# A change to a kernel

A Trainium2 kernel in raw Bass. Each change is traced through the code before it is run; then its result is given, and at the end why.

## The inputs

From the reference program:

~~~python
D_MODEL = 2048
BATCH = 1
SEQ = 256
DEPTH = 1
Q_BLOCK = 128
SWA_HEADS = 8
SWA_KV_HEADS = 2
SWA_HEAD_DIM = 64
SWA_WINDOW = 128
SB_HEADS = 4
SB_HEAD_DIM = 128
NSA_HEADS = 8
NSA_KV_HEADS = 2
NSA_HEAD_DIM = 64
CMP_BLOCK = 32
CMP_STRIDE = 16
CMP_HIDDEN = 256
SEL_BLOCK = 64
SEL_TOPK = 8
NSA_WINDOW = 512
D_FF = -(-8 * D_MODEL // (3 * 256)) * 256
NEG = -1e30
SEL_FORCE = 1e9
RMS_EPS = 1e-6
IN_SPLITS = (
    SWA_HEADS * SWA_HEAD_DIM, SWA_KV_HEADS * SWA_HEAD_DIM, SWA_KV_HEADS * SWA_HEAD_DIM,
    SB_HEADS * SB_HEAD_DIM, SB_HEADS * SB_HEAD_DIM, SB_HEADS * SB_HEAD_DIM,
    NSA_HEADS * NSA_HEAD_DIM,
    NSA_KV_HEADS * NSA_HEAD_DIM, NSA_KV_HEADS * NSA_HEAD_DIM,
    NSA_KV_HEADS * NSA_HEAD_DIM, NSA_KV_HEADS * NSA_HEAD_DIM,
    NSA_KV_HEADS * NSA_HEAD_DIM, NSA_KV_HEADS * NSA_HEAD_DIM,
    3 * NSA_HEADS,
    3 * D_MODEL,
)
N_IN = sum(IN_SPLITS)
kernel_name = "hybrid_swa_stickbreak_nsa_block"
_drawn_inputs = setup_inputs
def setup_inputs(seed: int = 0) -> dict:
    key = jax.random.key(seed)
    ks = jax.random.split(key, 20)
    f32 = jnp.float32
    def nrm(k, shape, fan_in):
        return jax.random.normal(k, shape, f32) * (fan_in ** -0.5)
    def gain(k, shape):
        return 1.0 + 0.02 * jax.random.normal(k, shape, f32)
    cmp_in = CMP_BLOCK * NSA_HEAD_DIM
    w_a = SWA_HEADS * SWA_HEAD_DIM
    w_b = SB_HEADS * SB_HEAD_DIM
    w_c = NSA_HEADS * NSA_HEAD_DIM
    return {
        "x": jax.random.normal(ks[0], (BATCH, SEQ, D_MODEL), f32),
        "norm_mix": gain(ks[1], (DEPTH, D_MODEL)),
        "w_in": nrm(ks[2], (DEPTH, D_MODEL, N_IN), D_MODEL),
        "swa_sinks": 0.5 * jax.random.normal(ks[3], (DEPTH, SWA_HEADS), f32),
        "cmp_pe_k": 0.1 * jax.random.normal(ks[4], (DEPTH, CMP_BLOCK, NSA_HEAD_DIM), f32),
        "cmp_w1_k": nrm(ks[5], (DEPTH, cmp_in, CMP_HIDDEN), cmp_in),
        "cmp_w2_k": nrm(ks[6], (DEPTH, CMP_HIDDEN, NSA_HEAD_DIM), CMP_HIDDEN),
        "cmp_pe_v": 0.1 * jax.random.normal(ks[7], (DEPTH, CMP_BLOCK, NSA_HEAD_DIM), f32),
        "cmp_w1_v": nrm(ks[8], (DEPTH, cmp_in, CMP_HIDDEN), cmp_in),
        "cmp_w2_v": nrm(ks[9], (DEPTH, CMP_HIDDEN, NSA_HEAD_DIM), CMP_HIDDEN),
        "w_branch_swa": nrm(ks[10], (DEPTH, w_a, D_MODEL), w_a),
        "w_branch_sb": nrm(ks[11], (DEPTH, w_b, D_MODEL), w_b),
        "w_branch_nsa": nrm(ks[12], (DEPTH, w_c, D_MODEL), w_c),
        "w_out": nrm(ks[13], (DEPTH, D_MODEL, D_MODEL), D_MODEL),
        "norm_ffn": gain(ks[14], (DEPTH, D_MODEL)),
        "w_gate": nrm(ks[15], (DEPTH, D_MODEL, D_FF), D_MODEL),
        "w_up": nrm(ks[16], (DEPTH, D_MODEL, D_FF), D_MODEL),
        "w_down": nrm(ks[17], (DEPTH, D_FF, D_MODEL), D_FF),
        "norm_final": gain(ks[18], (D_MODEL,)),
    }
def setup_inputs(seed=0):
    import zlib
    import numpy as np
    out = dict(_drawn_inputs(seed))
    spreads = {}
    factors = {'norm_mix': 4.566,
     'swa_sinks': 21.219,
     'cmp_pe_k': 8.0,
     'cmp_pe_v': 2.958,
     'norm_ffn': 4.038,
     'norm_final': 8.078}
    for name, (base, spread) in spreads.items():
        noise = np.random.default_rng([zlib.crc32(name.encode()), seed]).standard_normal(out[name].shape)
        drawn = base * np.exp(spread * noise) if base else spread * noise
        out[name] = jnp.asarray(drawn.astype(out[name].dtype))
    for name, factor in factors.items():
        out[name] = (out[name] * factor).astype(out[name].dtype)
    return out
~~~

## The kernel

This version passes the check below. Parts that the changes do not touch are left out, as marked.

~~~python
from contextlib import ExitStack
import concourse.bass as bass
from concourse import mybir
F32 = mybir.dt.float32
F32R = mybir.dt.float32r
ALU = mybir.AluOpType
ACT = mybir.ActivationFunctionType
AX_X = mybir.AxisListType.X
P = 128
TT = 2
S = TT * P
D = 2048
KD = D // P
W = 512
NC_D = D // W
# ... lines 16 to 19 left out
HEADS = 8
PAIRS = HEADS // 2
# ... lines 22 to 31 left out
QC, KCMP, VCMP, KSEL, VSEL, KWIN, VWIN = 2304, 2816, 2944, 3072, 3200, 3328, 3456
GC, NGC = 3584, 24
GATES = 3608
N_PROJ = GATES
WQ = 480
UK = 2
RING = 4
UPC = KD // UK
N_QKV = -(-N_PROJ // WQ)
U_MIX = N_QKV * UPC
U_OUT = U_MIX + 12 * UPC + 12 * 2
U_FFN = U_OUT + NC_D * UPC
LAG = 3
Q4 = W // 2
# ... lines 46 to 51 stand in the diff
X_PIECES = [(0, W // 2), (W // 2, W)] + [(_c * W, (_c + 1) * W) for _c in range(1, NC_D)]
GATE_COL = [GATES + 2 * D, GATES, GATES + D]
def mix_plan():
    plan, u = [], U_MIX
    for g in range(12):
        plan.append(("gate", g, u))
# ... lines 58 to 71 left out
def ffn_plan():
    plan = []
    for h, (a, b) in enumerate(HALVES):
        for i in range(a, b):
            g, up = ([(what, i, j) for j in range(UPC)] for what in ("gate", "up"))
            plan += g[0:5] if i == a else [last[4], g[0], g[1], g[2], last[5], last[6], last[7], g[3], g[4]]
            plan += [up[0], g[5], g[6], up[1], g[7], up[2], up[3]]
            last = up
        d = [[("down", (h, c), j) for j in range(2 * (b - a))] for c in range(NC_D)]
        plan += [d[0][0], last[4], d[0][1], last[5], d[0][2], last[6], last[7]] + d[0][3:] + d[1] + d[2] + d[3]
    return plan
FFN = ffn_plan()
# ... lines 84 to 89 stand in the diff
ACT_LO_AT = {v if i + 1 in (b for _, b in HALVES) else v + LAG: i for v, i in ACT_T_AT.items()}
KD_H = [2 * (b - a) for a, b in HALVES]
# ... lines 92 to 101 stand in the diff
for _q, (_k, _i, _u, _n) in enumerate(CHUNKS):
    for _j in range(_n):
        CHUNK_OF[_u + _j] = (_q, _j)
MLP_AT = [4, 6]
# ... lines 106 to 119 left out
PREP = [(0, "c", KCMP, 0), (1, "c", VCMP, 1), (2, "q", QC, 0), (3, "q", QC, 1), (4, "k", KSEL, 0), (5, "k", KWIN, 1),
# ... lines 121 to 151 left out
def build_layer(nc, x_in, norm_mix, w_in, sinks, pe_k, w1_k, w2_k, pe_v, w1_v, w2_v,
                w_br_a, w_br_b, w_br_c, w_out, norm_ffn, w_gate, w_up, w_down, norm_final, out):
    ctx = ExitStack()
    with ctx:
        top = [nc.sbuf_base + (MOVING - nc.sbuf_base) % LINE]
        def at(name, shape, offset, dt=F32):
            return nc.alloc_sbuf_tensor_at(name, [P] + shape, dt, offset=offset)
# ... lines 159 to 170 left out
        ident = place("identity", [P])
        gainT = place("gains_T", [4, KD])
        sumsq = place("sumsq", [TT, NC_D])
        stat = place("stat", [6, TT])
        rstd = place("rstd", [TT])
        sumsq_end = place("sumsq_of_last_columns", [1])
        X = place("x", [TT, D])
# ... lines 178 to 180 left out
        low = top[0]
# ... lines 182 to 188 left out
        mid = top[0]
# ... lines 190 to 213 left out
        h2T_hi = at("h2T_hi", [KD, S], mid, F32R)
        h2T_lo = at("h2T_lo", [KD, S], mid + 4 * KD * S, F32R)
        span = [low]
        def follow_on(name, shape, dt=F32):
# ... lines 218 to 220 left out
            t = at(name, shape, span[0], dt)
            span[0] += n
            assert span[0] <= mid, name
            return t
        actT_hi = follow_on("actT_hi", [KH, S], F32R)
        actT_lo = follow_on("actT_lo", [KH, S], F32R)
# ... lines 227 to 237 stand in the diff
        assert ext_at + 4 * 3 * 4 * Q4 <= nc.sbuf_top
        h_sb = at("h2_two_blocks", [2, 2, P], low + 8 * KD * S)
        h_sum = at("h2_sums", [2, 4, P], low + 8 * KD * S + 4 * 4 * P)
        gfin = at("norm_final", [D], mid)
        xs = X[:, :, :].rearrange("p t d -> p (t d)")
# ... lines 243 to 259 left out
        bank = [ctx.enter_context(nc.psum_tensor(f"bank{i}", [P, W], F32)) for i in range(8)]
        def sem(name):
            return ctx.enter_context(nc.semaphore(name))
# ... lines 263 to 266 left out
        unit_used = sem("unit_used")
        emptied = {"act": sem("emptied_by_act"), "dve": sem("emptied_by_dve")}
# ... lines 269 to 287 left out
        prep_done = sem("prep_done")
# ... lines 289 to 316 left out
        h_copied = sem("h2_blocks_copied")
        h_summed = sem("h2_summed")
        h_sum_hi = sem("h2_sums_hi_ready")
        h_sum_lo = sem("h2_sums_ready")
# ... lines 321 to 326 stand in the diff
        act_full = sem("act_rows_ready")
        aT_full = sem("actT_full")
        aT_hi = sem("actT_hi_ready")
        added = sem("result_added")
# ... lines 331 to 346 left out
        def blocks(w):
# ... lines 348 to 355 left out
        block = ctx.enter_context(nc.Block())
        @block.sync
        def _(sp):
# ... lines 359 to 411 left out
            for u in range(U_FFN, U_END):
                what, i, j = FFN[u - U_FFN]
                free(u - RING + 1)
                if what == "down":
                    k0 = 4 * HALVES[i[0]][0] + UK * j
# ... lines 417 to 419 left out
            for t in range(TT):
                for n in range(NC_D // 2):
                    for name, c in (("dve", DVE_OUT[t][n]), ("act", ACT_OUT[t][n])):
# ... lines 423 to 425 left out
                        sp.dma_start(out_b[:, t, c * W:(c + 1) * W], X[:, t, c * W:(c + 1) * W]).then_inc(stored, 16)
            sp.wait_ge(stored, 16 * TT * NC_D)
        @block.gpsimd
        def _(pool):
# ... lines 430 to 433 left out
            select(ident[:, :], [[-1, P]], 0, 1, ALU.not_equal, 1.0).then_inc(ident_ready, 1)
# ... lines 435 to 471 left out
            for n, w in enumerate((w1_k, w1_v)):
                for a in range(N_PIECE):
                    ks = slice(MLP_PIECE * a, MLP_PIECE * (a + 1))
# ... lines 475 to 481 stand in the diff
                last.then_inc(q_rows_ready, 1)
            for h in range(SB_HEADS):
                pool.wait_ge(z_sp, h + 1)
# ... lines 485 to 489 left out
                if h == SB_HEADS - 1:
                    pool.dma_start(X[:, :, :], x_b).then_inc(x_again, 16)
            pool.wait_ge(unit_used, AT["up", NC_F - 1, UPC - 1] + 1)
# ... lines 493 to 501 left out
        def _(pe):
# ... lines 503 to 517 left out
            def unit(u, lhs, q, j, n, width=W):
                pe.wait_ge(lo_ready, u + 1)
                m = products(u % RING, lhs, q % 2, j == 0, j == n - 1, UK * j, width)
                m.then_inc(unit_used, 1)
            def pair_free(q):
                if q >= 2:
                    how = evac_engine(q - 2)
                    pe.wait_ge(emptied[how], evac_count(q - 2))
            def straight(u):
# ... lines 527 to 532 left out
                if kind == "branch":
                    s = i // NC_D
                    pe.wait_ge(values_read, (CMP + 1, N_SOFT, N_SOFT + SB_HEADS)[s])
                    lhs = (yT_hi[:, s % 2, :, :], yT_lo[:, s % 2, :, :])
                elif kind == "out":
                    lhs = (hT_hi, hT_lo)
                    if i == 0:
                        pe.wait_ge(t_lo, UPC + j + 1)
                else:
                    lhs = (hT_hi, hT_lo)
# ... lines 543 to 551 left out
                dst = bank[7][HD * h:HD * (h + 1), :]
                pe.matmul(dst[:, S:2 * S], v[0], pT[:, i % 2, h, 0:S], start=True, stop=False)
                return pe.matmul(dst[:, S + P:2 * S], v[1], pT[:, i % 2, h, S:3 * P], start=False, stop=True)
            def mixer_step(k):
# ... lines 556 to 563 stand in the diff
                        pe.wait_ge(scores_sb, CMP + 1)
                    if p == 9:
                        pe.wait_ge(scores_sb, N_SOFT)
                    dst = bank[4 + b]
                    if what == "q":
                        if b == 0:
                            pe.wait_ge(q_rows_ready, 1 if col == QC else 2)
# ... lines 571 to 591 left out
                for n, at_slot in enumerate(MLP_AT):
                    if k == at_slot:
                        pe.wait_ge(prep_done, 2)
# ... lines 595 to 696 left out
            def follow(u):
                mixer_step(u - U_MIX)
                for m in range(NC_D):
                    if u == merge_T_at(m):
                        pe.wait_ge(emptied["dve"], evac_count(branch_q[2 * NC_D + m]))
# ... lines 702 to 708 left out
                    if u == out_T_at(m):
                        pe.wait_ge(emptied["dve"], evac_count(out_q[m]))
                        for g in range(2):
                            n = 2 * UPC + 2 * m + g
                            pe.wait_ge(t_lo, n - 1)
                            if m >= 1:
                                pe.wait_ge(h_summed, sum(j <= 2 * m + g - 2 for j in SEVEN))
                            transposes_of_rows(n, 4 + g, X[:, :, (4 * m + 2 * g) * P:(4 * m + 2 * g + 2) * P])
            def act_transposes(i):
                if i >= 1:
                    pe.wait_ge(aT_lo, 2 * i)
                for t in range(TT):
                    pe.wait_ge(act_full, i * TT + t + 1)
                    for g in range(2):
# ... lines 723 to 725 left out
                        if t == TT - 1:
                            m.then_inc(aT_full, 1)
            opened = set()
            def into(i, b, q, lhs, rhs, stop):
                l_hi, l_lo = lhs
                r_hi, r_lo = rhs
                dst = bank[b][:, q * Q4:(q + 1) * Q4]
                pe.matmul(dst, l_hi, r_hi, start=(i, b) not in opened, stop=False, skip_group_check=True)
                opened.add((i, b))
                pe.matmul(dst, l_hi, r_lo, start=False, stop=False, skip_group_check=True)
# ... lines 736 to 767 stand in the diff
                    if j == 0 and i == 0:
                        pair_free(Q_FFN)
                    elif j == 0 and half_of(i) != half_of(i - 1):
                        pe.wait_ge(added, TT * (NC_D - 1))
                    elif j == 0:
# ... lines 773 to 776 left out
                    products(u % RING, (h2T_hi, h2T_lo), 0, j == 0, j == UPC - 1, UK * j).then_inc(unit_used, 1)
                elif what == "up":
# ... lines 779 to 781 left out
                    elif j == 0:
                        pe.wait_ge(up_emptied, i)
                        if half_of(i) != half_of(i - 1):
                            pe.wait_ge(added, TT * NC_D)
                    pe.wait_ge(lo_ready, u + 1)
                    up_unit(u, i, j).then_inc(unit_used, 1)
                else:
                    h, c = i
                    n, done = KD_H[h], TT * (NC_D * h + c - 1)
                    if j == 0 and c == 0:
                        pe.wait_ge(silu_ready, HALVES[h][1])
                    elif j == 0 and c == 1:
# ... lines 794 to 804 stand in the diff
                n = KD_H[1]
                def finishing(t, halves):
                    for j in range(n - RING, n):
                        u = AT["down", LAST_DOWN, j]
                        if t == 0:
                            pe.wait_ge(lo_ready, u + 1)
                        m = products(u % RING, (actT_hi, actT_lo), LAST_DOWN[1] % 2, False, j == n - 1, UK * j,
                                     tiles=(t,), halves=halves, apart=True)
                        if t == TT - 1 and 1 in halves:
                            m.then_inc(unit_used, 1)
# ... lines 815 to 839 left out
            for u in range(UPC):
                if u == 0:
# ... lines 842 to 849 left out
                    first_pass(hT_hi, wlo, False).then_inc(unit_used, 1)
# ... lines 851 to 881 left out
        def _(act):
            def split(u):
                s = u % RING
                if u >= RING:
                    act.wait_ge(unit_used, u - RING + 1)
                if is_seven(u):
                    act.wait_ge(w_summed, N_SEVEN[u] + 1)
# ... lines 889 to 892 left out
                if is_seven(u):
                    n = N_SEVEN[u]
                    if n >= 2:
                        act.wait_ge(unit_used, SEVENS[n - 2] + 1)
                    act.activation(ext_hi[:, n % 2, :, :], t_sum[:, :, :], ACT.Copy).then_inc(ext_hi_ready, 1)
            def split_in_loop(u0, rounds, units, cols=W):
                s = u0 % RING
                act.wait_ge(raw_ready[s], rounds * 16 + landed(u0))
                act.wait_ge(unit_used, units + (u0 - RING + 1))
                act.activation(whi[:, s, :, 0:cols], raw[:, s, :, 0:cols], ACT.Copy).then_inc(hi_ready, 1)
            def hi_of_transposed(n, b, dst, gain):
                act.wait_ge(t_full, n + 1)
                src = bank[b][:, :].rearrange("p (k s) -> p k s", k=UK)
                if gain is None:
                    act.activation(dst, src, ACT.Copy).then_inc(t_hi, 1)
# ... lines 908 to 911 left out
            def square(t, c, junk, done):
                if done:
                    act.wait_ge(squares, done)
                act.activation(junk[:, :], X[:, t, c * W:(c + 1) * W], ACT.Square,
                               accum_out=sumsq[:, t, c:c + 1]).then_inc(squares, 1)
            def root(n, tiles=slice(0, TT)):
                act.wait_ge(mean_ready, n)
                act.activation(stat[:, 1, tiles], stat[:, 0, tiles], ACT.Sqrt).then_inc(root_ready, 1)
            def gate_silu(v, i):
                act.wait_ge(unit_used, v + 1)
# ... lines 922 to 925 left out
                for t in range(TT):
                    last = act.activation(silu[:, t, :], bank[t][:, :], ACT.Silu, scale=rstd[:, t:t + 1])
                last.then_inc(silu_ready, 1)
            def copy_products(v, i):
# ... lines 930 to 936 stand in the diff
                    b0 = 4 * (i - HALVES[half_of(i)][0]) + 2 * g
                    act.activation(actT_hi[:, b0:b0 + 2, :], bank[4 + g][:, :].rearrange("p (k s) -> p k s", k=UK),
                                   ACT.Copy).then_inc(aT_hi, 1)
            def copy_blocks(m, g):
                k0 = 4 * m + 2 * g
                act.wait_ge(t_full, 2 * UPC + 2 * m + g + 1)
                act.wait_ge(h_sum_hi, sum(j < 2 * m + g - 1 for j in SEVEN))
                act.activation(h_sb[:, g, 0, :], bank[4 + g][:, 0:P], ACT.Copy, scale=gainT[:, 1, k0:k0 + 1])
                act.activation(h_sb[:, g, 1, :], bank[4 + g][:, S + P:2 * S], ACT.Copy,
                               scale=gainT[:, 1, k0 + 1:k0 + 2]).then_inc(h_copied, 1)
            def hi_of_sums(n, g):
                act.wait_ge(h_summed, n + 1)
                act.activation(h2S_hi[:, n, :, :], h_sum[:, g, :, :], ACT.Copy).then_inc(h_sum_hi, 1)
            def follow(v):
                q, j = CHUNK_OF.get(v, (0, 0))
                kind, i, _, n = CHUNKS[q]
                if j == n - 1 and kind == "gate":
                    act.wait_ge(unit_used, v + 1)
                    act.wait_ge(rstd_ready, 1)
                    if i >= SIG:
                        act.wait_ge(emptied["dve"], evac_count(branch_q[i - SIG]))
                    for t in range(TT):
                        last = act.activation(sig[:, i % SIG, t, :], bank[2 * (q % 2) + t][:, :], ACT.Sigmoid,
                                              scale=rstd[:, t:t + 1])
                    last.then_inc(emptied["act"], 1)
                if v in GATE_END:
# ... lines 963 to 975 stand in the diff
                        for g in range(2):
                            hi_of_transposed(UPC + 2 * m + g, 4 + g, hT_hi[:, 4 * m + 2 * g:4 * m + 2 * g + 2, :], None)
                    if v == out_T_at(m):
                        for g in range(2):
                            k0 = 4 * m + 2 * g
                            if 2 * m + g in SEVEN:
# ... lines 982 to 990 left out
            def mixer_step(k):
                if k < 0:
                    return
                if k == NSA_GATES_SLOT:
                    act.wait_ge(emptied["dve"], N_QKV)
                    act.activation(gsig[:, :, :], proj[:, :, GC:GC + NGC], ACT.Sigmoid).then_inc(nsa_gates, 1)
                for n, at_slot in enumerate(MLP_AT):
                    if k == at_slot:
# ... lines 999 to 1001 left out
                        act.activation(hid[:, :], bank[6 + n][:, 0:MLP_W], ACT.Copy).then_inc(sums_read, 1)
# ... lines 1003 to 1030 left out
                if k in PROBS_T_AT:
                    i = PROBS_T_AT[k]
                    act.wait_ge(probsT_full, i + 1)
                    if soft(i)[0] == "cmp":
                        act.activation(pT[:, i % 2, 0, 0:S], bank[6][:, 0:S], ACT.Copy).then_inc(probsT, 1)
                    else:
                        act.activation(pT[:, i % 2, :, 0:P], bank[7][:, 0:S].rearrange("p (h s) -> p h s", h=2), ACT.Copy)
                        act.activation(pT[:, i % 2, :, P:3 * P], bank[6][:, :].rearrange("p (h s) -> p h s", h=2),
                                       ACT.Copy).then_inc(probsT, 1)
# ... lines 1040 to 1050 left out
            act.dma_start(raw[:, 0, :, 0:WQ], win_b[:, 0:UK, 0:WQ]).then_inc(raw_ready[0], 16)
            def gains(n, a):
                act.wait_ge(gains_full, n)
                src = bank[2][:, KD * a.start:KD * a.stop].rearrange("p (a k) -> p a k", k=KD)
                act.activation(gainT[:, a, :], src, ACT.Copy).then_inc(gains_ready, 1)
# ... lines 1056 to 1071 left out
            with act.Fori(0, (N_QKV - 2) // 2) as i:
                for j in range(2 * UPC):
                    split_in_loop(UPC + j, i * (2 * UPC // RING), i * (2 * UPC), WQ)
            for u in range(U_MIX - UPC, U_END + LAG):
                if u < U_END:
                    split(u)
# ... lines 1078 to 1083 stand in the diff
                act.wait_ge(gained, n + 1)
                piece = X[:, t, n * W:(n + 1) * W]
                act.activation(piece, piece, ACT.Copy, scale=rstd[:, t:t + 1]).then_inc(scaled["act"], 1)
            act.wait_ge(added, TT * (NC_D + c) + 1)
            square(0, c, bank[7], 2 * TT * NC_D + TT * c)
# ... lines 1089 to 1092 left out
            for h, total in enumerate((sumsq[:, 1, c:c + 1], sumsq_end[:, :])):
                act.wait_ge(added, TT * (NC_D + c) + 2 + h)
                act.wait_ge(squares, 2 * TT * NC_D + TT * c + 1 + h)
                act.activation(bank[7][:, 0:Q4], X[:, 1, c * W + h * Q4:c * W + (h + 1) * Q4], ACT.Square,
                               accum_out=total).then_inc(squares, 1)
# ... lines 1098 to 1103 left out
            act.dma_start(out_b[:, 1, n * W:(n + 1) * W], X[:, 1, n * W:(n + 1) * W]).then_inc(stored, 16)
        @block.vector
        def _(dve):
            def chain(ins):
                link(dve, "dve", ins)
            def split_unit(slot, count, cols=W):
                dve.wait_ge(hi_ready, count)
                lo, w, hi = (m[:, slot, :, 0:cols] for m in (wlo, raw, whi))
                dve.tensor_tensor(lo, w, hi.bitcast(F32), ALU.subtract).then_inc(lo_ready, 1)
            def sums_of_weights(u):
# ... lines 1114 to 1117 left out
                quarter = raw[:, u % RING, :, :].rearrange("p k (c n) -> p (k c) n", c=2)
# ... lines 1119 to 1121 left out
                dve.tensor_tensor(t_sum[:, 2, :], quarter[:, 2, :], quarter[:, 1, :], ALU.subtract).then_inc(w_summed, 1)
            def split(u):
# ... lines 1124 to 1126 left out
                if is_seven(u):
                    n = N_SEVEN[u]
                    dve.wait_ge(ext_hi_ready, n + 1)
                    dve.tensor_tensor(ext_lo[:, n % 2, :, :], t_sum[:, :, :], ext_hi[:, n % 2, :, :].bitcast(F32),
                                      ALU.subtract).then_inc(ext_ready, 1)
                if is_seven(u + 1) and is_seven(u):
                    sums_of_weights(u + 1)
            def sums_of_h2(m, g):
                k0 = 4 * m + 2 * g
                gain = [gainT[:, 1, k0 + k:k0 + k + 1] for k in range(UK)]
                dve.wait_ge(h_copied, SEVEN.index(2 * m + g) + 1)
                s1, s2, s3, s4 = (h_sum[:, g, r, :] for r in range(4))
# ... lines 1139 to 1142 left out
                dve.scalar_tensor_tensor(s4, bank[4 + g][:, S:S + P], gain[1], s2, ALU.mult,
                                         ALU.subtract).then_inc(h_summed, 1)
            def lo_of_sums(n, g):
                dve.wait_ge(h_sum_hi, n + 1)
                dve.tensor_tensor(h2S_lo[:, n, :, :], h_sum[:, g, :, :], h2S_hi[:, n, :, :].bitcast(F32),
                                  ALU.subtract).then_inc(h_sum_lo, 1)
            def up_rows(v, i):
                dve.wait_ge(unit_used, v + 1)
                dve.wait_ge(p_copied, i + 1)
                if i >= 1:
                    dve.wait_ge(aT_full, 2 * i)
                quarter = act_rows[:, :, :].rearrange("p t (c n) -> p (t c) n", c=2)
                two, three, seven = (bank[b][:, :].rearrange("p (q c) -> p q c", q=2) for b in (2, 3, 7))
                chain(dve.tensor_tensor(u_two[:, :], p_sb[:, 0, :], p_sb[:, 1, :], ALU.add))
                chain(dve.tensor_tensor(u_four[:, :, :], seven, u_two[:, :].unsqueeze(1).to_broadcast([P, 2, Q4]), ALU.add))
                dve.tensor_tensor(p_sb[:, 1, :], seven[:, 0, :], u_four[:, 1, :], ALU.add)
                chain(dve.tensor_tensor(quarter[:, 1:3, :], two, u_four[:, :, :], ALU.add))
                dve.tensor_tensor(quarter[:, 0:4:3, :], three, p_sb[:, :, :], ALU.add).then_inc(up_emptied, 1)
                dve.wait_ge(up_emptied, i + 1)
                dve.wait_ge(silu_ready, i + 1)
# ... lines 1163 to 1168 stand in the diff
                    b0 = 4 * (i - HALVES[half_of(i)][0]) + 2 * g
                    dve.tensor_tensor(actT_lo[:, b0:b0 + 2, :], bank[4 + g][:, :].rearrange("p (k s) -> p k s", k=UK),
                                      actT_hi[:, b0:b0 + 2, :].bitcast(F32), ALU.subtract).then_inc(aT_lo, 1)
            def add_down(v, h, c):
                cols = slice(c * W, (c + 1) * W)
                if (h, c) == LAST_DOWN:
                    dve.wait_ge(tile0_full, 1)
                    dve.tensor_tensor(X[:, 0, cols], bank[2 * (c % 2)][:, :], X[:, 0, cols], ALU.add).then_inc(added, 1)
                    norm(3, 3 * TT * NC_D - TT + 1, slice(0, 1))
                    scale_out(0)
                    for half, src in enumerate((bank[2 * (c % 2) + 1], bank[LAST_BANK])):
                        if half == 0:
                            dve.wait_ge(tile1_half_full, 1)
                        else:
                            dve.wait_ge(unit_used, v + 1)
                        piece = X[:, 1, c * W + half * Q4:c * W + (half + 1) * Q4]
                        dve.tensor_tensor(piece, src[:, 0:Q4], piece, ALU.add).then_inc(added, 1)
                    dve.wait_ge(squares, 3 * TT * NC_D)
                    chain(dve.tensor_reduce(out=stat[:, 2, 1:2], in_=sumsq[:, 1, :], axis=AX_X, op=ALU.add))
                    chain(dve.tensor_scalar(stat[:, 3, 1:2], stat[:, 2, 1:2], 1.0 / D, EPS, ALU.mult, ALU.add))
                    dve.wait_ge(squares, 3 * TT * NC_D + 1)
                    dve.scalar_tensor_tensor(stat[:, 0, 1:2], sumsq_end[:, :], 1.0 / D, stat[:, 3, 1:2],
# ... lines 1191 to 1196 stand in the diff
                    dve.tensor_tensor(X[:, t, cols], bank[2 * (c % 2) + t][:, :], X[:, t, cols], ALU.add).then_inc(added, 1)
            def scale_out(t):
                dve.wait_ge(rstd_ready, 3 + t)
                dve.wait_ge(gfin_ready, 16)
                for n in DVE_OUT[t]:
                    piece = X[:, t, n * W:(n + 1) * W]
# ... lines 1203 to 1209 left out
            def lo_of_transposed(n, b, lo, hi, gain):
                dve.wait_ge(t_hi, n + 1)
                src = bank[b][:, :].rearrange("p (k s) -> p k s", k=UK)
                if gain is None:
                    dve.tensor_tensor(lo, src, hi.bitcast(F32), ALU.subtract).then_inc(t_lo, 1)
# ... lines 1215 to 1219 left out
            def norm(n, done, tiles=slice(0, TT)):
                dve.wait_ge(squares, done)
                total, mean = (stat[:, r, tiles] for r in (2, 0))
                chain(dve.tensor_reduce(out=total, in_=sumsq[:, tiles, :], axis=AX_X, op=ALU.add))
                dve.tensor_scalar(mean, total, 1.0 / D, EPS, ALU.mult, ALU.add).then_inc(mean_ready, 1)
# ... lines 1225 to 1238 left out
            def empty_projection(pair, cols, w=WQ):
                for t in range(TT):
                    last = dve.tensor_scalar(proj[:, t, cols], bank[2 * pair + t][:, 0:w], rstd[:, t:t + 1], None, ALU.mult)
                last.then_inc(emptied["dve"], 1)
            def follow(v):
                q, j = CHUNK_OF.get(v, (0, 0))
                kind, i, _, n = CHUNKS[q]
                pair = q % 2
                if j == n - 1 and kind == "qkv":
                    dve.wait_ge(unit_used, v + 1)
                    empty_projection(pair, slice(i * WQ, min((i + 1) * WQ, N_PROJ)), width(v))
                if j == n - 1 and kind == "branch":
                    s, c = i // NC_D, i % NC_D
                    dve.wait_ge(unit_used, v + 1)
                    dve.wait_ge(emptied["act"], evac_count(gate_q[i]))
# ... lines 1254 to 1260 left out
                    last.then_inc(emptied["dve"], 1)
                if j == n - 1 and kind == "out":
                    dve.wait_ge(unit_used, v + 1)
                    dve.wait_ge(x_again, 16)
                    for t in range(TT):
                        last = dve.tensor_tensor(X[:, t, i * W:(i + 1) * W], bank[2 * pair + t][:, :],
                                                 X[:, t, i * W:(i + 1) * W], ALU.add)
                    last.then_inc(emptied["dve"], 1)
                if v in UP_END:
# ... lines 1270 to 1275 stand in the diff
                for m in range(NC_D):
                    for g in range(2):
                        k0 = 4 * m + 2 * g
                        if v == merge_T_at(m):
                            lo_of_transposed(UPC + 2 * m + g, 4 + g, hT_lo[:, k0:k0 + 2, :], hT_hi[:, k0:k0 + 2, :], None)
                        if v == out_T_at(m):
                            lo_of_transposed(2 * UPC + 2 * m + g, 4 + g, h2T_lo[:, k0:k0 + 2, :],
# ... lines 1283 to 1287 left out
            def prepare(p):
                _, what, col, b = PREP[p]
# ... lines 1290 to 1310 left out
                last.then_inc(prep_done, 1)
            def quadrant_sum():
                dve.wait_ge(ident_ready, 1)
                dve.tensor_reduce(out=fold[:, :], in_=ident[:, :].rearrange("p (q c) -> p c q", q=4), axis=AX_X,
                                  op=ALU.add).then_inc(fold_ready, 1)
# ... lines 1316 to 1345 left out
            def normalised(i):
                kind, pr = soft(i)
                dve.wait_ge(exps, i + 1)
                if kind == "cmp":
# ... lines 1350 to 1355 left out
                    gate = gsig[:, :, :].rearrange("p t (a r b) -> p t r a b", a=2, b=3)[:, :, :, :, 0]
# ... lines 1357 to 1367 left out
                else:
                    chain(dve.reciprocal(sm[:, 4, :, :], sm[:, 1, :, :]))
                    b = 1 if kind == "sel" else 2
                    gate = gsig[:, :, :].rearrange("p t (h b) -> p t h b", b=3)[:, :, pr:HEADS:PAIRS, b]
# ... lines 1372 to 1498 left out
~~~

## The check

Each version is built for the chip and then run in the instruction-level simulator with its race detector on. The run must end, and the outputs must be finite and agree with the reference within bounds. A version can fail by a data race, a semaphore race, a deadlock, NaN or inf, wrong values, a read of memory that it has not written, or a refusal by the build. The simulator fills memory that was never written with NaN and refuses most reads of bytes that still belong to an earlier tile.

## Change 1, to the kernel above

~~~diff
--- before.py
+++ after.py
@@ -46,6 +46,8 @@
 HALVES = ((0, 6), (6, NC_F))
 KH = 4 * max(b - a for a, b in HALVES)
 SEVEN = (0, 1, 2, 4, 5, 7)
+DOWN_SEVEN = ((1, 4, 6, 9), (1, 4, 7))
+DOWN_COLS = ((1, 2, 3), (1, 2))
 SIG = 6
 LINE = 512
 MOVING, STATIONARY = 128, 192
@@ -84,6 +86,7 @@
 U_END = U_FFN + len(FFN)
 AT = {entry: U_FFN + n for n, entry in enumerate(FFN)}
 GATE_END = {AT["gate", i, UPC - 1]: i for i in range(NC_F)}
+GATE_END_0 = AT["gate", 0, UPC - 1]
 UP_END = {AT["up", i, UPC - 1]: i for i in range(NC_F)}
 ACT_T_AT = {AT[("down", (h, 0), 5) if i == b - 1 else ("gate", i + 1, 5)]: i
             for h, (a, b) in enumerate(HALVES) for i in range(a, b)}
@@ -92,10 +95,23 @@
 DOWN_END = {AT["down", (h, c), KD_H[h] - 1]: (h, c) for h in range(2) for c in range(NC_D)}
 LAST_DOWN = (1, NC_D - 1)
 LAST_BANK = 6
+def by_sevens(h, c):
+    return c in DOWN_COLS[h]
+def folded(h, c):
+    return sum((g, b) <= (h, c) for g in range(2) for b in DOWN_COLS[g])
 def is_seven(u):
-    return U_FFN <= u < U_END and FFN[u - U_FFN][0] == "up" and FFN[u - U_FFN][2] in SEVEN
+    if not U_FFN <= u < U_END:
+        return False
+    what, i, j = FFN[u - U_FFN]
+    if what == "down":
+        return by_sevens(*i) and j in DOWN_SEVEN[i[0]]
+    return what == "up" and j in SEVEN
 SEVENS = [u for u in range(U_FFN, U_END) if is_seven(u)]
 N_SEVEN = {u: n for n, u in enumerate(SEVENS)}
+DOWN_MID = {AT["down", (h, c), DOWN_SEVEN[h][-1]]: (h, c) for h in range(2) for c in DOWN_COLS[h]}
+ACT_SUM_AT = {AT["down", (h, 0), 3 + 2 * n]: (h, n) for h in range(2) for n in range(len(DOWN_SEVEN[h]))}
+def act_sums(h, n):
+    return h * len(DOWN_SEVEN[0]) + n
 def half_of(i):
     return next(h for h, (a, b) in enumerate(HALVES) if a <= i < b)
 CHUNK_OF = {}
@@ -227,11 +243,15 @@
         silu = follow_on("silu", [TT, W])
         act_rows = follow_on("act_rows", [TT, W])
         p_sb = follow_on("products_1_6", [2, Q4])
+        a_sum = p_sb[:, :, :].rearrange("p q c -> p (q c)").rearrange("p (r s) -> p r s", r=4)
         u_two = follow_on("sum_1_6", [Q4])
         u_four = follow_on("sums_4_3", [2, Q4])
         t_sum = follow_on("weight_sums", [3, Q4])
         h2S_hi = follow_on("h2_sums_hi", [len(SEVEN), 4, P], F32R)
         h2S_lo = follow_on("h2_sums_lo", [len(SEVEN), 4, P], F32R)
+        assert span[0] + 2 * 2 * 16 * P <= mid
+        aS = [at("act_sums_%d" % n, [2, 4, P], span[0] + n * 32 * P if n < 2 else low + 8 * KH * S + (n - 2) * 32 * P, F32R)
+              for n in range(4)]
         ext_at = mid + 8 * KD * S + (MOVING - STATIONARY) % LINE
         ext_hi = at("weight_sums_hi", [2, 3, Q4], ext_at, F32R)
         ext_lo = at("weight_sums_lo", [2, 3, Q4], ext_at + 2 * 3 * 4 * Q4, F32R)
@@ -321,6 +341,11 @@
         w_summed = sem("weights_summed")
         ext_hi_ready = sem("weight_sums_hi_ready")
         ext_ready = sem("weight_sums_ready")
+        a_summed = sem("act_summed")
+        a_sum_hi = sem("act_sums_hi_ready")
+        a_sum_lo = sem("act_sums_ready")
+        down_copied = sem("down_products_copied")
+        down_folded = sem("down_products_folded")
         silu_ready = sem("silu_ready")
         p_copied = sem("products_copied")
         up_emptied = sem("up_banks_emptied")
@@ -475,7 +500,7 @@
                     pool.wait_ge(unit_used, UPC + 6 * (N_PIECE * n + a))
                     pool.dma_start(w1[n][:, ks, :], blocks(w)[:, ks, :]).then_inc(w1_ready[n], 16)
             for n, col in enumerate((QC, QA)):
-                pool.wait_ge(emptied["dve"], N_QKV) if n == 0 else pool.wait_ge(prep_done, 4)
+                pool.wait_ge(emptied["dve"], -(-KCMP // WQ)) if n == 0 else pool.wait_ge(prep_done, 4)
                 for t in range(TT):
                     heads = proj[:, t, col:col + HEADS * HD].rearrange("p (a r d) -> p r a d", a=2, r=PAIRS)
                     last = pool.tensor_copy(q_rows[:, t, :, :, :], heads)
@@ -556,8 +581,8 @@
                 if k in PREP_AT:
                     p = PREP_AT[k]
                     _, what, col, b = PREP[p]
-                    if p == 0:
-                        pe.wait_ge(emptied["dve"], N_QKV)
+                    if p in (0, 5):
+                        pe.wait_ge(emptied["dve"], -(-(col + P) // WQ))
                     if p >= 2:
                         pe.wait_ge(prep_done, p - 1)
                     if p == 6:
@@ -736,32 +761,48 @@
                 return pe.matmul(dst, l_lo, r_hi, start=False, stop=stop, skip_group_check=True)
             def quarters(u, k, c):
                 return tuple(m[:, u % RING, k, c * Q4:(c + 1) * Q4] for m in (whi, wlo))
-            def up_unit(u, i, j):
+            def block_unit(u, key, lhs, k0, sums, two, three, stop):
                 def block(k, t):
-                    return tuple(m[:, UK * j + k, t * P:(t + 1) * P] for m in (h2T_hi, h2T_lo))
-                stop = j == UPC - 1
+                    return tuple(m[:, k0 + k, t * P:(t + 1) * P] for m in lhs)
                 if not is_seven(u):
                     for k in range(UK):
-                        into(i, 3, 0, block(k, 0), quarters(u, k, 0), stop)
-                        into(i, 2, 0, block(k, 0), quarters(u, k, 1), stop)
-                        into(i, 2, 1, block(k, 1), quarters(u, k, 0), stop)
-                        m = into(i, 3, 1, block(k, 1), quarters(u, k, 1), stop)
+                        into(key, three, 0, block(k, 0), quarters(u, k, 0), stop)
+                        into(key, two, 0, block(k, 0), quarters(u, k, 1), stop)
+                        into(key, two, 1, block(k, 1), quarters(u, k, 0), stop)
+                        m = into(key, three, 1, block(k, 1), quarters(u, k, 1), stop)
                     return m
-                n, e = SEVEN.index(j), N_SEVEN[u] % 2
-                if i == 0:
-                    pe.wait_ge(h_sum_lo, n + 1)
+                e = N_SEVEN[u] % 2
                 def total(r):
-                    return tuple(m[:, n, r, :] for m in (h2S_hi, h2S_lo))
+                    return tuple(m[:, r, :] for m in sums)
                 def extra(r):
                     return tuple(m[:, e, r, :] for m in (ext_hi, ext_lo))
-                into(i, 6, 0, block(0, 0), quarters(u, 0, 0), True)
-                into(i, 3, 0, block(1, 0), quarters(u, 1, 0), stop)
-                into(i, 2, 0, total(3), quarters(u, 1, 1), stop)
-                into(i, 6, 1, total(1), quarters(u, 0, 1), True)
+                into(key, 6, 0, block(0, 0), quarters(u, 0, 0), True)
+                into(key, three, 0, block(1, 0), quarters(u, 1, 0), stop)
+                into(key, two, 0, total(3), quarters(u, 1, 1), stop)
+                into(key, 6, 1, total(1), quarters(u, 0, 1), True)
                 pe.wait_ge(ext_ready, N_SEVEN[u] + 1)
-                into(i, 7, 0, total(0), extra(0), True)
-                into(i, 7, 1, total(2), extra(1), True)
-                return into(i, 2, 1, block(1, 1), extra(2), stop)
+                into(key, 7, 0, total(0), extra(0), True)
+                into(key, 7, 1, total(2), extra(1), True)
+                return into(key, two, 1, block(1, 1), extra(2), stop)
+            def up_unit(u, i, j):
+                sums = None
+                if is_seven(u):
+                    n = SEVEN.index(j)
+                    if i == 0:
+                        pe.wait_ge(h_sum_lo, n + 1)
+                    sums = (h2S_hi[:, n, :, :], h2S_lo[:, n, :, :])
+                return block_unit(u, ("up", i), (h2T_hi, h2T_lo), UK * j, sums, 2, 3, j == UPC - 1)
+            def down_unit(u, h, c, j):
+                sums = None
+                if is_seven(u):
+                    n = DOWN_SEVEN[h].index(j)
+                    if c == DOWN_COLS[h][0]:
+                        pe.wait_ge(a_sum_lo, act_sums(h, n) + 1)
+                    elif n == 0:
+                        pe.wait_ge(down_folded, folded(h, c) - 1)
+                    sums = (aS[n][:, 0, :, :], aS[n][:, 1, :, :])
+                pair = 2 * (c % 2)
+                return block_unit(u, ("down", h, c), (actT_hi, actT_lo), UK * j, sums, pair, pair + 1, j == KD_H[h] - 1)
             def ffn_unit(u):
                 what, i, j = FFN[u - U_FFN]
                 if what == "gate":
@@ -794,11 +835,16 @@
                         pe.wait_ge(up_emptied, HALVES[h][1])
                     elif j == 0:
                         pe.wait_ge(added, done)
+                    if i == LAST_DOWN and j == 0:
+                        pe.wait_ge(down_folded, folded(h, c))
                     if c == 0:
                         pe.wait_ge(aT_lo, 2 * (HALVES[h][0] + j // 2 + 1))
                     if i == LAST_DOWN and j >= n - RING:
                         return
                     pe.wait_ge(lo_ready, u + 1)
+                    if by_sevens(h, c):
+                        down_unit(u, h, c, j).then_inc(unit_used, 1)
+                        return
                     products(u % RING, (actT_hi, actT_lo), c % 2, j == 0, j == n - 1, UK * j,
                              apart=i == LAST_DOWN).then_inc(unit_used, 1)
             def last_units():
@@ -930,7 +976,20 @@
                 act.wait_ge(unit_used, v + 1)
                 if i >= 1:
                     act.wait_ge(up_emptied, i)
+                if i == HALVES[1][0]:
+                    act.wait_ge(down_folded, len(DOWN_COLS[0]))
                 act.activation(p_sb[:, :, :].rearrange("p q c -> p (q c)"), bank[6][:, :], ACT.Copy).then_inc(p_copied, 1)
+            def copy_down_products(v, h, c):
+                act.wait_ge(unit_used, v + 1)
+                if c == DOWN_COLS[h][0]:
+                    act.wait_ge(a_sum_lo, act_sums(h, len(DOWN_SEVEN[h])))
+                else:
+                    act.wait_ge(down_folded, folded(h, c) - 1)
+                act.activation(p_sb[:, :, :].rearrange("p q c -> p (q c)"), bank[6][:, :], ACT.Copy)\
+                   .then_inc(down_copied, 1)
+            def hi_of_act_sums(h, n):
+                act.wait_ge(a_summed, act_sums(h, n) + 1)
+                act.activation(aS[n][:, 0, :, :], a_sum[:, :, :], ACT.Copy).then_inc(a_sum_hi, 1)
             def hi_of_act(i):
                 for g in range(2):
                     act.wait_ge(aT_full, 2 * i + g + 1)
@@ -963,13 +1022,17 @@
                     gate_silu(v, GATE_END[v])
                 if v in UP_END:
                     copy_products(v, UP_END[v])
+                if v in DOWN_MID:
+                    copy_down_products(v, *DOWN_MID[v])
+                if v - 1 in ACT_SUM_AT:
+                    hi_of_act_sums(*ACT_SUM_AT[v - 1])
                 if v in ACT_T_AT:
                     hi_of_act(ACT_T_AT[v])
                 if v in DOWN_END and DOWN_END[v][0] == 1 and DOWN_END[v] != LAST_DOWN:
                     c = DOWN_END[v][1]
                     for t in range(TT):
-                        act.wait_ge(added, TT * (NC_D + c) + t + 1)
-                        square(t, c, bank[7], 2 * TT * NC_D + TT * c + t)
+                        act.wait_ge(added, TT * (NC_D + c) + (TT if by_sevens(1, c) else t + 1))
+                        square(t, c, bank[5], 2 * TT * NC_D + TT * c + t)
                 mixer_step(v - U_MIX)
                 for m in range(NC_D):
                     if v == merge_T_at(m):
@@ -1078,6 +1141,8 @@
                 follow(u - LAG)
                 if u - LAG == out_T_at(NC_D - 1):
                     root(2)
+                if u == GATE_END_0:
+                    act.activation(stat[:, 5, :], ident[:, 0:TT], ACT.Silu)
             c = NC_D - 1
             act.activation(stat[:, 5, :], ident[:, 0:TT], ACT.Sqrt)
             def scale_piece(t, n):
@@ -1163,6 +1228,37 @@
                 for t in range(TT):
                     dve.scalar_tensor_tensor(act_rows[:, t, :], act_rows[:, t, :], rstd[:, t:t + 1], silu[:, t, :],
                                              ALU.mult, ALU.mult).then_inc(act_full, 1)
+            def sums_of_act(h, n):
+                k0 = UK * DOWN_SEVEN[h][n]
+                if n >= 2:
+                    dve.wait_ge(aT_full, 2 * HALVES[h][1])
+                both = u_four[:, :, :]
+                chain(dve.tensor_tensor(both, actT_hi[:, k0:k0 + 2, :].bitcast(F32), actT_lo[:, k0:k0 + 2, :].bitcast(F32),
+                                        ALU.add))
+                (a11, a12), (a21, a22) = ((both[:, k, 0:P], both[:, k, P:S]) for k in range(UK))
+                s1, s2, s3, s4 = (a_sum[:, r, :] for r in range(4))
+                dve.tensor_tensor(s3, a12, a11, ALU.subtract)
+                chain(dve.tensor_tensor(s1, a12, a22, ALU.add))
+                chain(dve.tensor_tensor(s2, s1, a11, ALU.subtract))
+                dve.tensor_tensor(s4, a21, s2, ALU.subtract).then_inc(a_summed, 1)
+            def lo_of_act_sums(h, n):
+                dve.wait_ge(a_sum_hi, act_sums(h, n) + 1)
+                dve.tensor_tensor(aS[n][:, 1, :, :], a_sum[:, :, :], aS[n][:, 0, :, :].bitcast(F32),
+                                  ALU.subtract).then_inc(a_sum_lo, 1)
+            def quarter_pairs(c):
+                blocks = X[:, :, :].rearrange("p t d -> p (t d)").rearrange("p (b n) -> p b n", n=Q4)
+                q = 2 * NC_D
+                return blocks[:, 2 * c + 1:2 * c + q + 1:q - 1, :], blocks[:, 2 * c:2 * c + q + 2:q + 1, :]
+            def fold_down(v, h, c):
+                seven = bank[7][:, :].rearrange("p (q c) -> p q c", q=2)
+                inner, outer = quarter_pairs(c)
+                dve.wait_ge(unit_used, v + 1)
+                dve.wait_ge(down_copied, folded(h, c))
+                chain(dve.tensor_tensor(u_two[:, :], p_sb[:, 0, :], p_sb[:, 1, :], ALU.add))
+                chain(dve.tensor_tensor(u_four[:, :, :], seven, u_two[:, :].unsqueeze(1).to_broadcast([P, 2, Q4]), ALU.add))
+                chain(dve.tensor_tensor(p_sb[:, 1, :], seven[:, 0, :], u_four[:, 1, :], ALU.add))
+                dve.tensor_tensor(inner, inner, u_four[:, :, :], ALU.add)
+                dve.tensor_tensor(outer, outer, p_sb[:, :, :], ALU.add).then_inc(down_folded, 1)
             def lo_of_act(i):
                 for g in range(2):
                     dve.wait_ge(aT_hi, 2 * i + g + 1)
@@ -1191,6 +1287,13 @@
                                              ALU.mult, ALU.add).then_inc(mean_ready, 1)
                     inverse_root(4, slice(1, 2))
                     scale_out(1)
+                    return
+                if by_sevens(h, c):
+                    dve.wait_ge(unit_used, v + 1)
+                    dve.wait_ge(down_folded, folded(h, c))
+                    for b, quarter in zip((2 * (c % 2), 2 * (c % 2) + 1), quarter_pairs(c)):
+                        dve.tensor_tensor(quarter, bank[b][:, :].rearrange("p (q c) -> p q c", q=2), quarter,
+                                          ALU.add).then_inc(added, 1)
                     return
                 for t in range(TT):
                     dve.wait_ge(unit_used, v + 1)
@@ -1270,6 +1373,12 @@
                     up_rows(v, UP_END[v])
                 if v in ACT_LO_AT:
                     lo_of_act(ACT_LO_AT[v])
+                if v in ACT_SUM_AT:
+                    sums_of_act(*ACT_SUM_AT[v])
+                if v - 1 in ACT_SUM_AT:
+                    lo_of_act_sums(*ACT_SUM_AT[v - 1])
+                if v in DOWN_MID:
+                    fold_down(v, *DOWN_MID[v])
                 if v in DOWN_END:
                     add_down(v, *DOWN_END[v])
                 mixer_step(v - U_MIX)
~~~

### Trace

1. Hunks in order.
 - Constants `DOWN_SEVEN`, `DOWN_COLS`, `GATE_END_0`.
 - `is_seven` widened to down units; new maps `DOWN_MID`, `ACT_SUM_AT`, `act_sums`, `folded`.
 - SBUF: view `a_sum` over `p_sb`; `aS[0..3]`, two after `h2S_lo`, two at `low + 8*KH*S`.
 - Five semaphores.
 - Pool and PE waits on `emptied["dve"]` lowered.
 - PE: `block_unit`, `down_unit`, a `down_folded` wait for the last column.
 - ACT: a wait in `copy_products`, new `copy_down_products`, `hi_of_act_sums`; squares moved to bank 5; a Silu on `stat[:, 5, :]`.
 - DVE: `sums_of_act`, `lo_of_act_sums`, `fold_down`, a new branch of `add_down`.

2. Schedule numbers. `D_FF` is 5632, so `NC_F` is 11, halves are (0,6) and (6,11), `KD_H` = [12, 10]. The plan runs `d[0][2], last[6], last[7]` and then `d[0][3:]` contiguously. Sums are made at j=3,5,7,9 in half 0 and 3,5,7 in half 1, with the lows one unit later, so every `v - 1` lookup lands on column 0. `act_sums` gives 0..3 and 4..6.

3. Lowered waits. Is `proj` read too early? Pool waits for ceil(2816/480)=6 chunks, columns 0..2879, and QC ends at 2816. PE p=0 waits for ceil(2944/480)=7, columns to 3360; VCMP ends at 3072, KSEL at 3200. p=5 (KWIN to 3456) waits for 8, which is every chunk. VWIN is beyond 3360, but p=5 comes first in `PREP`. ACT keeps its own `N_QKV` wait for the gates. Any aliasing of `q_rows` stands in omitted lines, so nothing is concluded there; the printed columns are covered.

4. `aS` memory. One entry is 2*4*128*4 = 4096 bytes = `32 * P`. `actT_hi` and `actT_lo` take 8*KH*S, so `aS[2]` lies on `silu` (4096) and `aS[3]` on `act_rows` (4096). Can a late transpose still read `act_rows`? For n>=2, `dve.wait_ge(aT_full, 2 * HALVES[h][1])` precedes the sums, and ACT's high copy follows `a_summed`. PE reaches that `aT_full` after `act_full`, hence after the silu read. In half 1 `gate_silu(v, 6)` waits for a unit issued after all half-0 down units. The two fresh entries need 8192 bytes under `mid`; the total cannot be formed from the printed lines.

5. Are the sums' inputs complete? Down j=9 reads blocks 18,19, from tile a+4. At n=3 (j=9) DVE has passed `lo_of_act` of the last tile at j=5, whose `aT_hi` wait implies `aT_full`, and PE gave that only after `aT_lo` 2*i, covering tile a+4. j=1,4,6 need tiles a, a+2, a+3, already observed likewise. Half 1's j=7 needs a+3. Same-engine reads are thus ordered by a semaphore path, one of the cures that the Trainium skill's Vector engine page names.

6. `p_sb` shared by three uses. `up_rows` ends its reads before `dve.wait_ge(up_emptied, i + 1)`, then the sums write `a_sum`. Sum n+1 follows `lo_of_act_sums` n, which waited for `a_sum_hi`. The first down copy of each half waits for `a_sum_lo` 4 or 7; later ones wait for `folded - 1`. Does half 1's first `copy_products` overwrite the last fold's input? `act.wait_ge(down_folded, len(DOWN_COLS[0]))`, 3, closes it. Within the sums, s1, s2 and the intermediate sum are chained; s4 carries `a_summed` behind s3 on a FIFO engine, with chained instructions between.

7. Banks 6 and 7. The first writer in a half waits for `a_sum_lo`, reached after `up_rows` waited for `p_copied`. Column 2 of half 0 waits for fold 1 at its j=1, column 3 for fold 2; half 1's column 2 waits for fold 4. Up tile 6 waits for `added` 8, after fold 3 and its copy. `LAST_DOWN`, using bank 6 again, waits for `folded(1,3)` = 5. ACT and DVE read banks 6 and 7 separately, after the last seven's unit, with no further write before the fold. The PSUM page warns that same-bank engine overlap is an error; these waits separate the accesses.

8. Starts. `opened` is keyed by ("down", h, c) and bank, so each bank gets one start per column, and its other half finds clear bits and overwrites. The PSUM page says `first_mm` clears bits, not data, over the bank. Both halves are then accumulated legally.

9. Algebra. Bank 6 holds A11·B11 and S2·T2; bank 7 S1·T1 and S3·T3. S1=a12+a22, S2=S1-a11 and S4=a21-S2 match the Winograd form with block and token indices swapped, and s4 agrees with the visible line of `sums_of_h2`. The S3 sign and T2's in-place formation depend on left-out lines and stay open. Fold reproduces the `up_rows` combinations.

10. Indexing of X. `blocks` has 16 quarters. For c=1 inner is 3 and 10 (row tile 0 right, tile 1 left), outer 2 and 11; for c=3 outer is 6 and 15, stop 16. Bank `pair` holds the inner products, `pair+1` the outer ones, matching the zip. `add_down` waits for the fold and still adds two counts; ACT squares wait for both.

11. Deadlock. At unit u ACT and DVE have finished follow up to u-4, and split(u) needs unit u-4. PE's fold wait at j=1 is for a follow 4 units earlier (j=9 of 12, or 7 of 10); `LAST_DOWN` waits for one 3 earlier. PE can finish those units first, and the splits needed are already made. Copy, fold and sum pairs occur at equal or ordered follow points, ACT before DVE's need. Extra-weight slots in down are reused after at least five units.

12. Bank 5 as square junk: its last users are the transposes, `hi_of_act(10)` and `lo_of_act(10)`; the square waits for `added`, a later DVE increment. `stat[:, 5, :]` is a scratch row, and printed readers use rows 0, 2, 3. New operands are F32R outputs from ACT and DVE, legal for the matmul.

13. Forecast: no printed line breaks. The riskiest new access is the write of `aS[2]` and `aS[3]` over `silu` and `act_rows`, closed by `dve.wait_ge(aT_full, 2 * HALVES[h][1])`. The residual risks are the unseen sign of S3 and the space assertion; a pass is expected.

Verdict before the run: it passes the check (chance of passing: 80 in 100).

### Result

The version passed the check. It also gave the right result on a Trainium2 chip.

## Why change 1 passed

A near version failed with a data race:

~~~text
PsumBankConflict: PSUM bank conflict (core 0): PE WRITE(bank6) and the earlier Activation READ(bank6) both use PSUM bank 6, partitions 0-31, and nothing orders them: the earlier instruction is Activation instruction #832 and engine PE is only synchronized with Activation instructions through #831.
Prior Instruction I-14864 : ACT Activation wait:S[down_products_folded]>=4 out=[dt.float32@products_1_6_95_set:[[512, 128], [1, 512]]] in=[dt.float32@bank6_set:[[512, 128], [1, 512]], 0, 1, 0] func=ActivationFunctionType.Copy  update:S[down_products_copied]++1
[cut]
~~~

From that version to this one:

~~~diff
--- before.py
+++ after.py
@@ -836,4 +836,6 @@
                     elif j == 0:
                         pe.wait_ge(added, done)
+                    if i == LAST_DOWN and j == 0:
+                        pe.wait_ge(down_folded, folded(h, c))
                     if c == 0:
                         pe.wait_ge(aT_lo, 2 * (HALVES[h][0] + j // 2 + 1))
~~~

The easiest place to break is bank 6. After the change it holds product sums for the folded down columns, and `LAST_BANK = 6` makes it the accumulator of half of the last column's second row tile. The last of the new reads is `copy_down_products` for column (1, 2).

The near version's message names that read: its wait is `down_folded>=4`, and `folded(1, 2) - 1` is 4. PE's write to bank 6 had no order after it. At the last column `pe.wait_ge(added, done)` asks for 2 * (4 + 3 - 1) = 12, which covers the columns through (1, 1) only.

The two added lines make PE wait for `folded(1, 3)`, which is 5. Before it raises that count, the fifth fold executes `dve.wait_ge(down_copied, folded(h, c))`, also 5, so ACT's read has ended before PE writes. No cycle follows: that fold sits three units earlier and needs only units PE has already issued.

In the kernel before the change, the last read of bank 6 before the last column's writes was `copy_products` for the last up tile. `up_rows` waited for `p_copied` before raising `up_emptied`, and PE waits for `up_emptied` at column 1. The deciding rule, two engines on one bank need an order, is in the message and on the PSUM page.

The trace in hindsight. Step 7 decided it: it found the reuse of bank 6 and the wait for `folded(1,3)` = 5, and step 11 showed that the wait can be met. Step 9 is false about S3, though not about T2, in "The S3 sign and T2's in-place formation depend on left-out lines", repeated in step 13 as "the unseen sign of S3": the sign is printed in `dve.tensor_tensor(s3, a12, a11, ALU.subtract)`; what is hidden is part of the weight sums. Steps 3, 4 and 9 left doubts resting on omitted lines: aliasing of `q_rows`, the room under `mid`, and the weight sums. The passing run settles these for the simulator, and the correct chip result supports the arithmetic.

To carry over. When a change gives a PSUM bank new readers, find the bank's next writer and check that its wait reaches the last new read, not only an earlier column's count.
